# F32R distance-bias constants, a staged branch-B sub-norm, early-split spill units, and larger page pools paid for by a smaller DMA scratch

A Trainium2 kernel in Tile, reviewed for correctness before it was run.

## The reference

~~~python
import math
import jax, jax.numpy as jnp
from jax import lax
import numpy as np
D_MODEL = 1024
BATCH = 1
SEQ = 1024
DEPTH = 1
GRID_W = 64
N_MEM = 256
BRANCH_W = 256
N_BRANCH = 5
NA_HEADS = 4
NA_HD = 64
NA_KH = 8
NA_KW = 16
DA_HEADS = 4
DA_QK = 32
DA_V = 64
Q_BLOCK = 128
ALIBI_BASE = 8.0
POOL_WINDOWS = (2, 4, 8, 16)
POOL_GROUPS = 4
POOL_GC = 64
SG_CHUNK = 128
SG_GROUPS = 4
SG_GC = 64
MEM_HEADS = 4
MEM_HD = 64
N_SLABS = 15
SLAB_COLS = N_SLABS * BRANCH_W
IN_COLS = SLAB_COLS + N_BRANCH * D_MODEL
EPS = 1e-6
kernel_name = "gated_parallel_hybrid_encoder"
def rmsnorm(x, g):
    xf = x.astype(jnp.float32)
    y = xf * lax.rsqrt(jnp.mean(xf * xf, axis=-1, keepdims=True) + EPS)
    return (y * g.astype(jnp.float32)).astype(x.dtype)
def alibi_slopes(n_heads):
    return jnp.asarray(np.array([2.0 ** (-ALIBI_BASE * (h + 1) / n_heads) for h in range(n_heads)], dtype=np.float32))
def neighbourhood_attention(q, k, v, rpb):
    B, T, H, hd = q.shape
    R = T // GRID_W
    KH = min(NA_KH, R)
    rows = np.arange(R)
    rs = np.clip(rows - KH // 2, 0, R - KH)
    row_idx = rs[:, None] + np.arange(KH)[None, :]
    cols = np.arange(GRID_W)
    cs = np.clip(cols - NA_KW // 2, 0, GRID_W - NA_KW)
    col_mask = (cols[None, :] >= cs[:, None]) & (cols[None, :] < cs[:, None] + NA_KW)
    roff = row_idx - rows[:, None] + NA_KH - 1
    coff = np.clip(cols[None, :] - cols[:, None], -(NA_KW - 1), NA_KW - 1) + NA_KW - 1
    bias = rpb.astype(jnp.float32)[:, roff[:, :, None, None], coff[None, None, :, :]]
    bias = bias.transpose(0, 1, 3, 2, 4)
    qg = q.reshape(B, R, GRID_W, H, hd)
    kg = k.reshape(B, R, GRID_W, H, hd)[:, row_idx]
    vg = v.reshape(B, R, GRID_W, H, hd)[:, row_idx]
    s = jnp.einsum('brqhd,brikhd->bhrqik', qg, kg).astype(jnp.float32) * (hd ** -0.5)
    s = s + bias[None]
    s = jnp.where(jnp.asarray(col_mask)[:, None, :], s, jnp.finfo(jnp.float32).min)
    p = jax.nn.softmax(s.reshape(B, H, R, GRID_W, KH * GRID_W), axis=-1)
    p = p.reshape(B, H, R, GRID_W, KH, GRID_W)
    o = jnp.einsum('bhrqik,brikhd->brqhd', p, vg.astype(jnp.float32))
    return o.reshape(B, T, H, hd).astype(q.dtype)
def diff_attention(q, k, v, lam):
    B, T, H, _, d = q.shape
    nb = T // Q_BLOCK
    slopes = alibi_slopes(H)
    qb = q.reshape(B, nb, Q_BLOCK, H, 2, d).transpose(1, 0, 2, 3, 4, 5)
    kpos = jnp.arange(T)
    vf = v.astype(jnp.float32)
    def block(args):
        qi, start = args
        s = jnp.einsum('bqhmd,bkhmd->bhmqk', qi, k).astype(jnp.float32) * (d ** -0.5)
        qpos = start + jnp.arange(Q_BLOCK)
        dist = jnp.abs(qpos[:, None] - kpos[None, :]).astype(jnp.float32)
        s = s - slopes[None, :, None, None, None] * dist
        p = jax.nn.softmax(s, axis=-1)
        a = p[:, :, 0] - lam * p[:, :, 1]
        return jnp.einsum('bhqk,bkhe->bqhe', a, vf)
    out = lax.map(block, (qb, jnp.arange(nb) * Q_BLOCK))
    return out.transpose(1, 0, 2, 3, 4).reshape(B, T, H, v.shape[-1]).astype(q.dtype)
def multiscale_pool_mixer(xc, c_w, c_scale):
    B, T, C = xc.shape
    xf = xc.astype(jnp.float32)
    csum = jnp.concatenate([jnp.zeros((B, 1, C), jnp.float32), jnp.cumsum(xf, axis=1)], axis=1)
    t = np.arange(T)
    outs = []
    for g, w in enumerate(POOL_WINDOWS):
        lo = np.clip(t - w // 2, 0, T - 1)
        hi = np.clip(t - w // 2 + w - 1, 0, T - 1)
        cnt = jnp.asarray((hi - lo + 1).astype(np.float32))
        sl = slice(g * POOL_GC, (g + 1) * POOL_GC)
        wsum = csum[:, hi + 1, sl] - csum[:, lo, sl]
        outs.append(wsum / cnt[None, :, None] - xf[:, :, sl])
    dlt = jnp.stack(outs, axis=2)
    y = jnp.einsum('btgc,gce->btge', dlt, c_w.astype(jnp.float32)).reshape(B, T, C)
    return (y * c_scale.astype(jnp.float32)).astype(xc.dtype)
def spatial_gating(u, v, ln_g, ln_b, ws, bs):
    B, T, C = v.shape
    vf = v.astype(jnp.float32)
    mu = jnp.mean(vf, axis=-1, keepdims=True)
    var = jnp.mean((vf - mu) ** 2, axis=-1, keepdims=True)
    vn = (vf - mu) * lax.rsqrt(var + EPS) * ln_g.astype(jnp.float32) + ln_b.astype(jnp.float32)
    vc = vn.reshape(B, T // SG_CHUNK, SG_CHUNK, SG_GROUPS, SG_GC)
    mixed = jnp.einsum('gps,bnsgc->bnpgc', ws.astype(jnp.float32), vc)
    mixed = mixed + bs.astype(jnp.float32).T[None, None, :, :, None]
    return (u.astype(jnp.float32) * mixed.reshape(B, T, C)).astype(u.dtype)
def memory_attention(q, k, v):
    s = jnp.einsum('bthd,bmhd->bhtm', q, k).astype(jnp.float32) * (q.shape[-1] ** -0.5)
    p = jax.nn.softmax(s, axis=-1)
    return jnp.einsum('bhtm,bmhd->bthd', p, v.astype(jnp.float32)).astype(q.dtype)
def hybrid_layer(x, mem, layer_idx, norm_g, w_in, b_gate, a_qn_g, a_kn_g, a_rpb,
                 b_qn_g, b_kn_g, b_lam_q1, b_lam_k1, b_lam_q2, b_lam_k2, b_sub_g,
                 c_w, c_scale, d_ln_g, d_ln_b, d_ws, d_bs,
                 m_norm_g, m_wkv, m_qn_g, m_kn_g, w_branch, w_out):
    B, T, _ = x.shape
    h = rmsnorm(x, norm_g)
    proj = h @ w_in
    (a_q, a_k, a_v, a_z, b_q, b_k, b_v, b_z, c_x, c_z,
     d_u, d_v, d_z, m_q, m_z) = jnp.split(proj[..., :SLAB_COLS], N_SLABS, axis=-1)
    qa = rmsnorm(a_q.reshape(B, T, NA_HEADS, NA_HD), a_qn_g)
    ka = rmsnorm(a_k.reshape(B, T, NA_HEADS, NA_HD), a_kn_g)
    va = a_v.reshape(B, T, NA_HEADS, NA_HD)
    y_a = neighbourhood_attention(qa, ka, va, a_rpb).reshape(B, T, BRANCH_W) * jax.nn.silu(a_z)
    qb = rmsnorm(b_q.reshape(B, T, DA_HEADS, 2, DA_QK), b_qn_g)
    kb = rmsnorm(b_k.reshape(B, T, DA_HEADS, 2, DA_QK), b_kn_g)
    vb = b_v.reshape(B, T, DA_HEADS, DA_V)
    lam_init = 0.8 - 0.6 * math.exp(-0.3 * layer_idx)
    lam = (jnp.exp(jnp.sum(b_lam_q1.astype(jnp.float32) * b_lam_k1.astype(jnp.float32)))
           - jnp.exp(jnp.sum(b_lam_q2.astype(jnp.float32) * b_lam_k2.astype(jnp.float32))) + lam_init)
    ob = diff_attention(qb, kb, vb, lam)
    ob = rmsnorm(ob, b_sub_g) * (1.0 - lam_init)
    y_b = ob.reshape(B, T, BRANCH_W) * jax.nn.silu(b_z)
    y_c = multiscale_pool_mixer(c_x, c_w, c_scale) * jax.nn.silu(c_z)
    y_d = spatial_gating(jax.nn.gelu(d_u), jax.nn.gelu(d_v), d_ln_g, d_ln_b, d_ws, d_bs) * jax.nn.silu(d_z)
    mkv = rmsnorm(mem, m_norm_g) @ m_wkv
    mk, mv = jnp.split(mkv, 2, axis=-1)
    M = mem.shape[1]
    qm = rmsnorm(m_q.reshape(B, T, MEM_HEADS, MEM_HD), m_qn_g)
    km = rmsnorm(mk.reshape(B, M, MEM_HEADS, MEM_HD), m_kn_g)
    vm = mv.reshape(B, M, MEM_HEADS, MEM_HD)
    y_m = memory_attention(qm, km, vm).reshape(B, T, BRANCH_W) * jax.nn.silu(m_z)
    merged = jnp.zeros_like(x)
    for i, y in enumerate((y_a, y_b, y_c, y_d, y_m)):
        g_logit = proj[..., SLAB_COLS + i * D_MODEL: SLAB_COLS + (i + 1) * D_MODEL] + b_gate[i]
        merged = merged + jax.nn.sigmoid(g_logit.astype(jnp.float32)).astype(x.dtype) * (y @ w_branch[i])
    return x + merged @ w_out
def setup_inputs(seed: int = 0) -> dict:
    key = jax.random.key(seed)
    ks = jax.random.split(key, 32)
    f32 = jnp.float32
    L, D = DEPTH, D_MODEL
    def nrm(k, shape, scale):
        return jax.random.normal(k, shape, f32) * scale
    return {
        "x": nrm(ks[0], (BATCH, SEQ, D), 1.0),
        "mem": nrm(ks[1], (BATCH, N_MEM, D), 1.0),
        "norm_g": 1.0 + nrm(ks[2], (L, D), 0.05),
        "w_in": nrm(ks[3], (L, D, IN_COLS), D ** -0.5),
        "b_gate": nrm(ks[4], (L, N_BRANCH, D), 0.01),
        "a_qn_g": 1.0 + nrm(ks[5], (L, NA_HD), 0.05),
        "a_kn_g": 1.0 + nrm(ks[6], (L, NA_HD), 0.05),
        "a_rpb": nrm(ks[7], (L, NA_HEADS, 2 * NA_KH - 1, 2 * NA_KW - 1), 0.1),
        "b_qn_g": 1.0 + nrm(ks[8], (L, DA_QK), 0.05),
        "b_kn_g": 1.0 + nrm(ks[9], (L, DA_QK), 0.05),
        "b_lam_q1": nrm(ks[10], (L, DA_QK), 0.1),
        "b_lam_k1": nrm(ks[11], (L, DA_QK), 0.1),
        "b_lam_q2": nrm(ks[12], (L, DA_QK), 0.1),
        "b_lam_k2": nrm(ks[13], (L, DA_QK), 0.1),
        "b_sub_g": 1.0 + nrm(ks[14], (L, DA_V), 0.05),
        "c_w": nrm(ks[15], (L, POOL_GROUPS, POOL_GC, POOL_GC), POOL_GC ** -0.5),
        "c_scale": 1.0 + nrm(ks[16], (L, POOL_GROUPS * POOL_GC), 0.1),
        "d_ln_g": 1.0 + nrm(ks[17], (L, SG_GROUPS * SG_GC), 0.05),
        "d_ln_b": nrm(ks[18], (L, SG_GROUPS * SG_GC), 0.02),
        "d_ws": nrm(ks[19], (L, SG_GROUPS, SG_CHUNK, SG_CHUNK), SG_CHUNK ** -0.5),
        "d_bs": 1.0 + nrm(ks[20], (L, SG_GROUPS, SG_CHUNK), 0.01),
        "m_norm_g": 1.0 + nrm(ks[21], (L, D), 0.05),
        "m_wkv": nrm(ks[22], (L, D, 2 * BRANCH_W), D ** -0.5),
        "m_qn_g": 1.0 + nrm(ks[23], (L, MEM_HD), 0.05),
        "m_kn_g": 1.0 + nrm(ks[24], (L, MEM_HD), 0.05),
        "w_branch": nrm(ks[25], (L, N_BRANCH, BRANCH_W, D), BRANCH_W ** -0.5),
        "w_out": nrm(ks[26], (L, D, D), (2.0 * D) ** -0.5),
    }
def reference(x, mem, norm_g, w_in, b_gate, a_qn_g, a_kn_g, a_rpb,
              b_qn_g, b_kn_g, b_lam_q1, b_lam_k1, b_lam_q2, b_lam_k2, b_sub_g,
              c_w, c_scale, d_ln_g, d_ln_b, d_ws, d_bs,
              m_norm_g, m_wkv, m_qn_g, m_kn_g, w_branch, w_out):
    for l in range(DEPTH):
        x = hybrid_layer(x, mem, l, norm_g[l], w_in[l], b_gate[l], a_qn_g[l], a_kn_g[l], a_rpb[l],
                         b_qn_g[l], b_kn_g[l], b_lam_q1[l], b_lam_k1[l], b_lam_q2[l], b_lam_k2[l], b_sub_g[l],
                         c_w[l], c_scale[l], d_ln_g[l], d_ln_b[l], d_ws[l], d_bs[l],
                         m_norm_g[l], m_wkv[l], m_qn_g[l], m_kn_g[l], w_branch[l], w_out[l])
    return x
_first_inputs = setup_inputs
def setup_inputs(seed=0):
    import zlib
    import numpy as np
    out = dict(_first_inputs(seed))
    spreads = {}
    factors = {'b_gate': 8.0,
     'a_qn_g': 8.0,
     'a_kn_g': 8.0,
     'a_rpb': 8.0,
     'b_qn_g': 5.92,
     'b_kn_g': 5.71,
     'b_lam_q1': 3.606,
     'b_lam_k1': 5.92,
     'b_lam_q2': 8.0,
     'b_lam_k2': 2.718,
     'b_sub_g': 6.744,
     'c_scale': 2.908,
     'd_ln_g': 8.0,
     'd_ln_b': 8.0,
     'd_bs': 8.0,
     'm_norm_g': 8.0,
     'm_qn_g': 8.0,
     'm_kn_g': 8.0}
    for name, (base, spread) in spreads.items():
        noise = np.random.default_rng([zlib.crc32(name.encode()), seed]).standard_normal(out[name].shape)
        drawn = base * np.exp(spread * noise) if base else spread * noise
        out[name] = __import__('jax').numpy.asarray(drawn.astype(out[name].dtype))
    for name, factor in factors.items():
        out[name] = (out[name] * factor).astype(out[name].dtype)
    return out
_narrow_inputs = setup_inputs
def setup_inputs(seed=0):
    out = dict(_narrow_inputs(seed))
    wider = {'a_rpb': 8.94,
     'b_lam_q2': 12.0,
     'b_sub_g': 3.2,
     'c_scale': 3.16,
     'd_ln_g': 3.32,
     'd_ln_b': 8.17,
     'd_bs': 12.0}
    for name, times in wider.items():
        mean = out[name].mean()
        out[name] = (mean + times * (out[name] - mean)).astype(out[name].dtype)
    return out
_drawn_inputs = setup_inputs
def setup_inputs(seed=0):
    import zlib
    import numpy as np
    out = dict(_drawn_inputs(seed))
    spreads = {}
    factors = {'a_qn_g': 2.684}
    for name, (base, spread) in spreads.items():
        noise = np.random.default_rng([zlib.crc32(name.encode()), seed]).standard_normal(out[name].shape)
        drawn = base * np.exp(spread * noise) if base else spread * noise
        out[name] = __import__('jax').numpy.asarray(drawn.astype(out[name].dtype))
    for name, factor in factors.items():
        out[name] = (out[name] * factor).astype(out[name].dtype)
    return out
~~~

## The kernel before

This version passed the check below.

Parts that the change does not touch are left out, as marked.

~~~python
import math
from contextlib import ExitStack
import numpy as np
import concourse.bass as bass
import concourse.tile as tile
from concourse import mybir
from concourse.masks import make_identity
F32 = mybir.dt.float32
F32R = mybir.dt.float32r
BF16 = mybir.dt.bfloat16
I32 = mybir.dt.int32
AF = mybir.ActivationFunctionType
ALU = mybir.AluOpType
AX = mybir.AxisListType
PSUM = bass.MemoryType.PSUM
P = 128
T = 1024
D = 1024
KT = D // P
NT = T // P
BW = 256
EPS = 1e-6
NEG = -1e30
LAM_INIT = 0.8 - 0.6 * math.exp(-0.3 * 0)
SLOPES = [2.0 ** (-8.0 * (h + 1) / 4) for h in range(4)]
GELU_C = math.sqrt(2.0 / math.pi)
A_Q, A_K, A_V, A_Z, B_Q, B_K, B_V, B_Z, C_X, C_Z, D_U, D_V, D_Z, M_Q, M_Z = [i * BW for i in range(15)]
GATE0 = 15 * BW
BR_A, BR_B, BR_C, BR_D, BR_M = range(5)
Z_COL = {BR_A: A_Z, BR_B: B_Z, BR_C: C_Z, BR_D: D_Z, BR_M: M_Z}
ORDER = """
# ... lines 32 to 40 left out
ba2.2'''' s1.2.0.1 ba2.3 s1.2.1.0 ba2.3' ba2.3'' s1.2.1.1 ba2.3''' ba3.0 ba3.1 ba3.0' ba2.3'''' ba3.2 ba3.0''
ba3.0''' bs0.0 s3.1.0.0 ba3.0'''' ba3.1' ba3.1'' ba3.2' s3.1.0.1 ba3.1''' s3.1.1.0 s3.1.1.1 s2.0.0.0 ba3.1''''
ba3.2'' s2.0.0.1 ba3.2''' ba3.2'''' s2.0.1.0 ba3.3 ba3.3' s2.0.1.1 ba3.3'' s3.0.0.0 ba3.3''' ds s3.0.0.1
s3.0.1.0 dv.0 dv.1 dv.3 dv.2 s3.0.1.1 s1.1.0.0 s1.1.0.1 bs1.0 ba3.3'''' bs0.1 du.0 du.2 du.1 du.3 bs1.1 s1.1.1.0
dm mn s1.1.1.1 cl0 mn' cl1 ch0 co0 co0' ch1 mk mk' s0.0.0.0 mv s0.0.0.1 co1 s0.0.1.0 avt co1' mq.0 mq.1 mq.0'
mq.1' mq.2 mq.2' mq.3 mq.3' ma0.0 ma0.1 s0.0.1.1 ma0.0' ma0.0'' av.0.0 s0.1.0.0 s0.1.0.1 ma0.1' ma1.0 ma1.0'
ma1.0'' ma2.0 av.0.1 avx0 ma1.1 ma1.1' s0.1.1.0 ma1.1'' ma0.1'' s0.1.1.1 ma2.0' ma2.1 av.1.0 ma3.1 av.1.1 avx1 s3.3.0.0 ma2.1'
# ... lines 48 to 54 left out
aa2.1''' s4.1.1.0 aa2.1'''' aa2.2'' aa2.2''' aa2.2'''' s4.1.1.1 z4.0.0 aa2.3 aa2.3' aa2.3'' aa2.3''' aa2.3''''
at3 aa3.0 aa3.3 z4.0.1 z4.1.0 aa3.0' aa3.0'' z4.1.1 aa3.0''' aa3.0'''' aa3.1 aa3.1' aa3.1'' aa3.1''' aa3.1''''
z2.0.0 aa3.2 aa3.2' aa3.2'' aa3.2''' w3.2 aa3.3' aa3.3'' w3.1 y3 z2.0.1 z2.1.0 w3.0 z2.1.1 aa3.3''' w3.3
aa3.2'''' g3.1.0 aa3.3'''' g3.2.0 g3.1.1 g3.2.1 g3.3.0 g3.3.1 y1 g3.0.0 w1.0 g1.0.0 g3.0.1 s1.3.0.1 s1.3.1.0
s1.3.1.1 s1.3.0.0 g1.0.1 w1.1 g1.1.0 w1.2 g1.1.1 g1.2.0 w1.3 g1.3.0 w2.0 g1.3.1 g1.2.1 y2 w2.1 g2.0.1 g2.0.0
w2.2 g2.1.1 w2.3 g2.2.0 g2.2.1 y4 g2.1.0 g2.3.1 g2.3.0 w4.0 w4.1 g4.0.0 g4.0.1 g4.1.0 w4.2 g4.1.1 w4.3 g4.2.0
w0.1 g4.3.0 w0.0 g4.2.1 y0 g4.3.1 g0.0.0 g0.0.1 g0.1.0 g0.1.1 w0.3 w0.2 g0.2.0 g0.3.0 g0.2.1 g0.3.1 op0.1 op0.2
op1.3 op0.0 op0.3 op1.2 op1.1 op2.0 op1.0 op2.3 op3.2 op3.3 op2.1 op2.2 op3.1 op3.0
""".split()
class Mixer:
    def __init__(self, tc, ctx, io, out):
        self.tc, self.nc, self.io, self.out = tc, tc.nc, io, out
        pool = lambda name, bufs=1, **kw: ctx.enter_context(tc.tile_pool(name=name, bufs=bufs, **kw))
        self.cst = pool("cst")
        self.hp = pool("hp")
        self.wp = pool("wp", 2)
        self.sp = pool("stk", 4)
        self.vp = pool("vp", 2)
        self.ap_ = pool("ap", 6)
        self.pp = pool("pp", 4)
        self.btp = pool("btp", 1)
        self.tp = pool("tp", 4)
        self.fp = pool("fp", 2)
        self.rp_ = pool("rp", 2)
        self.sm = pool("sm", 4)
        self.psg = pool("psg", 2, space=PSUM)
        self.pss = pool("pss", 2, space=PSUM)
        self.pst = pool("pst", 2, space=PSUM)
        self.drp = pool("drp", space=bass.MemoryType.DRAM)
        self.n = 0
        self.tags = {}
        self.ys, self.wb, self.acc, self.done, self.mrg = {}, {}, {}, {}, []
        self.ay = None
        self.scratch()
    def nm(self, s):
        self.n += 1
        return f"{s}_{self.n}"
    def track(self, tag, t):
        self.tags[t.tensor.name if hasattr(t, "tensor") else t.name] = tag
        return t
    def in_order(self):
        seen, last = set(), {}
        for ins in self.nc.cur_bb.bb.instructions:
            for o in ins.outs:
                ap = getattr(o, "bass_ap", None)
                name = ap.tensor.name if ap is not None else None
                tag = self.tags.get(name)
                if tag is None or name in seen:
                    continue
                seen.add(name)
                prev = last.get(tag)
                if prev is not None and prev is not ins:
                    self.tc.add_manual_dep(
                        ins, prev.name,
                        mybir.DependencyInfo(mybir.DependencyClass.NoSync, mybir.DependencyReason.DATA),
                        reason="slot order")
                last[tag] = ins
    def const(self, shape, dtype, s):
        return self.cst.tile(shape, dtype, name=s, tag=s)
    def big(self, s):
        return self.track("S", self.sp.tile([P, 2 * T], F32, tag="S", name=self.nm(s)))
    def vbig(self, s):
        return self.track("V", self.vp.tile([P, 2 * T], F32, tag="V", name=self.nm(s)))
    def unit(self, s):
        return self.track("a", self.ap_.tile([P, T], F32, tag="a", name=self.nm(s)))
    def page(self, s):
        return self.track("p", self.pp.tile([P, T], F32, tag="p", name=self.nm(s)))
    def tmp(self, s="t2k"):
        return self.track("t", self.tp.tile([P, 512], F32, tag="t", name=self.nm(s)))
    def ftmp(self, s="ft"):
        return self.track("f", self.fp.tile([P, 512], F32, tag="f", name=self.nm(s)))
    def btile(self, s):
        return self.track("bt", self.btp.tile([P, 14 * 64], F32, tag="bt", name=self.nm(s)))
    def raw(self, s="raw"):
        return self.track("r", self.rp_.tile([P, 512], F32, tag="r", name=self.nm(s)))
    def small(self, n, s, dtype=F32):
        w, tag, bufs = (8, "s8", 20) if n <= 8 else (16, "s16", 8)
        return self.track(tag, self.sm.tile([P, w], dtype, tag=tag, name=self.nm(s), bufs=bufs))[:, 0:n]
    def bank(self, s="g"):
        return self.track("g", self.psg.tile([P, 512], F32, tag="g", name=self.nm(s)))
    def tbank(self, s="t"):
        return self.track("pt", self.pst.tile([P, 512], F32, tag="t", name=self.nm(s)))
    def sbank(self, s="s"):
        return self.track("s", self.pss.tile([P, T], F32, tag="s", name=self.nm(s)))
    def scratch(self):
        self.sz = {}
        self.yp = {}
        self.gs = {}
        self.ybn = [self.dram("ybn0"), self.dram("ybn1")]
        for br in range(5):
            for hf in range(2):
                self.sz[br, hf] = self.dram(f"sz{br}{hf}")
                self.yp[br, hf] = self.dram(f"yp{br}{hf}")
    def dram(self, name, shape=(P, T)):
        return self.drp.tile(list(shape), F32, name=name, tag=name)
    def rsqrt(self, ss, n, scale, eps):
# ... lines 151 to 161 left out
        return y
    def split(self, hi, lo, src):
        nc = self.nc
        nc.scalar.copy(out=hi.bitcast(F32R), in_=src)
        nc.vector.tensor_tensor(out=lo.bitcast(F32R), in0=src, in1=hi, op=ALU.subtract)
    def idents(self):
        nc, c = self.nc, self.const
        self.ident = c([P, P], F32, "ident")
        make_identity(nc, self.ident)
        self.identr = c([P, P], F32R, "identr")
        nc.vector.tensor_copy(out=self.identr, in_=self.ident)
    def setup(self):
        nc, io = self.nc, self.io
        c = self.const
        self.blk = c([P, 2], F32, "blk")
        nc.vector.memset(self.blk, 0.0)
        nc.vector.memset(self.blk[0:64, 0:1], 1.0 / 64)
        nc.vector.memset(self.blk[64:P, 1:2], 1.0 / 64)
        bc = self.btile("bc")
        cc = self.page("cc")
        nc.gpsimd.dma_start(out=cc[:, 0:384], in_=io["c_mix"])
        pv = self.page("pv")
        nc.gpsimd.dma_start(out=pv[:, 0:448], in_=io["p_vec"].partition_broadcast(P))
        self.pc = c([P, 47], F32, "pc")
        nc.gpsimd.dma_start(out=self.pc, in_=io["p_col"])
        self.ce = c([P, 32], F32, "ce")
        nc.gpsimd.dma_start(out=self.ce, in_=io["c_edge"])
        self.bg = self.pc[:, 0:40].rearrange("p (b j) -> p b j", b=5)
        self.bs, self.csc, self.gsub = self.pc[:, 40:44], self.pc[:, 44:46], self.pc[:, 46:47]
        self.cinv = self.ce.rearrange("p (h c) -> p h c", h=2)
        self.alk = bc[:, 0:128].rearrange("p (n c) -> p n c", n=NT)
        self.alq = bc[:, 128:256].rearrange("p (n c) -> p n c", n=NT)
        nc.scalar.copy(out=bc[:, 0:256], in_=cc[:, 0:256])
        self.dmat = bc[:, 256:320].bitcast(BF16)
        nc.scalar.copy(out=self.dmat, in_=cc[:, 256:384])
        self.identS = bc[:, 320:576].bitcast(BF16).rearrange("p (h c) -> p h c", h=4)
        for h in range(4):
            nc.scalar.activation(out=self.identS[:, h, :], in_=self.ident, func=AF.Copy, scale=SLOPES[h])
        def gain(o, d, name, scale):
            g = c([P, d], F32, name)
            nc.vector.scalar_tensor_tensor(out=g, in0=pv[:, o:o + d], scalar=scale, in1=pv[:, o + d:o + 2 * d],
                                           op0=ALU.mult, op1=ALU.mult)
            return g
        self.gB = gain(0, 32, "gB", 32 ** -0.5)
        self.gA = gain(64, 64, "gA", 64 ** -0.5)
        self.gM = gain(192, 64, "gM", 64 ** -0.5)
        lm = pv[:, 320:448].rearrange("p (i x d) -> p i x d", i=2, x=2)
        nc.vector.tensor_tensor(out=lm[:, :, 0, :], in0=lm[:, :, 0, :], in1=lm[:, :, 1, :], op=ALU.mult)
        ls = self.small(2, "ls")
        nc.vector.reduce_sum(out=ls, in_=lm[:, :, 0, :], axis=AX.X)
        nc.scalar.activation(out=ls, in_=ls, func=AF.Exp)
        self.neglam = c([P, 1], F32, "neglam")
        nc.vector.scalar_tensor_tensor(out=self.neglam, in0=ls[:, 1:2], scalar=-LAM_INIT, in1=ls[:, 0:1],
                                       op0=ALU.add, op1=ALU.subtract)
        nc.vector.tensor_scalar(out=self.pc[:, 0:40], in0=self.pc[:, 0:40], scalar1=0.5, scalar2=None, op0=ALU.mult)
        nc.vector.tensor_scalar(out=self.gsub, in0=self.gsub, scalar1=1.0 - LAM_INIT, scalar2=None, op0=ALU.mult)
    def norm_T(self, src, g, hi, lo):
        nc = self.nc
        st = {}
        def load(i):
            xt = st[i] = self.unit("xt")
            nc.sync.dma_start(out=xt, in_=src[i * P:(i + 1) * P, :])
        def gain():
            row = self.unit("gb")
            nc.sync.dma_start(out=row[0:1, :], in_=g.rearrange("(o d) -> o d", o=1))
            unscale = self.tmp("un")[0:1, 0:P]
            nc.vector.memset(unscale, -1.0 / 8192)
            st["g"] = self.sbank("gp")
            for q in range(2):
                nc.tensor.matmul(out=st["g"][:, q * 512:(q + 1) * 512], lhsT=unscale,
                                 rhs=row[0:1, q * 512:(q + 1) * 512], start=True, stop=True)
        def work(i):
            xt = st.pop(i)
# ... lines 235 to 238 left out
            nc.vector.scalar_tensor_tensor(out=xn, in0=xt, scalar=r, in1=st["g"], op0=ALU.mult, op1=ALU.mult)
            yield
            for q in range(2):
                ps = self.tbank("xT")
                for c in range(4):
                    k = q * 4 + c
                    nc.tensor.transpose(out=ps[:, c * P:(c + 1) * P], in_=xn[:, k * P:(k + 1) * P],
                                        identity=self.ident)
                self.split(hi[q][:, :, i * P:(i + 1) * P], lo[q][:, :, i * P:(i + 1) * P],
                           ps.rearrange("p (a b) -> p a b", a=4))
        return load, gain, work
# ... lines 250 to 259 left out
    def make_h(self):
        self.hh = [self.hp.tile([P, 4, T], F32, name=f"hh{i}", tag=f"hh{i}") for i in range(2)]
        self.hl = [self.hp.tile([P, 4, T], F32, name=f"hl{i}", tag=f"hl{i}") for i in range(2)]
# ... lines 263 to 265 left out
    def load_w(self, src, segs, whole=False):
        nc = self.nc
        wh = self.wp.tile([P, KT, 256], F32, tag="wh", name=self.nm("wh"))
        wl = self.wp.tile([P, KT, 256], F32, tag="wl", name=self.nm("wl"))
# ... lines 270 to 280 left out
        return wh, wl
    def split_w(self, hi, lo, src):
        nc = self.nc
        nc.scalar.copy(out=hi.bitcast(F32R), in_=src)
# ... lines 285 to 378 left out
    def v_prep(self, w, tp, tiles, nk, hat=None):
        ps = self.gemm_tok(w, tp, hat)
        for pr in range(2):
            self.v_split(tiles[pr][:, tp * 2:tp * 2 + 2], ps[:, :, pr * P:(pr + 1) * P])
    def v_split(self, v, src):
        nc = self.nc
        src = src.rearrange("p k (j d) -> p k j d", j=2)
# ... lines 386 to 393 left out
    def b_att(self, h, pr, v):
# ... lines 395 to 397 left out
        for qi in range(2):
# ... lines 399 to 403 left out
            for m in range(2):
                ps = self.sbank()
                for hf in range(2):
                    diag = qt // 4 == hf
                    nc.tensor.matmul(out=ps[:, hf * 512:(hf + 1) * 512], lhsT=q[0:112, m, qs].bitcast(F32R),
                                     rhs=k[0:112, m, hf * 512:(hf + 1) * 512].bitcast(F32R), start=True,
                                     stop=not diag)
                    if diag:
                        nc.tensor.matmul(out=ps[:, qs], lhsT=self.identS[:, h, :], rhs=self.dmat, start=False,
                                         stop=True)
                nc.vector.tensor_reduce(out=nmx[:, m:m + 1], in_=ps, axis=AX.X, op=ALU.max, negate=True)
                pe = self.page("pB")
                nc.scalar.activation(out=pe, in_=ps, func=AF.Exp, bias=nmx[:, m:m + 1],
# ... lines 417 to 420 left out
            nc.vector.tensor_scalar(out=r[:, 1:2], in0=r[:, 1:2], scalar1=self.neglam, scalar2=None, op0=ALU.mult)
            nc.gpsimd.tensor_scalar(out=pm[1], in0=pm[1], scalar1=r[:, 1:2], scalar2=0.0, op0=ALU.mult, op1=ALU.add)
            nc.vector.scalar_tensor_tensor(out=pm[0], in0=pm[0], scalar=r[:, 0:1], in1=pm[1], op0=ALU.mult,
                                           op1=ALU.add)
            pms.append(pm[0])
            yield
        aT = []
        for g in range(2):
            hi, lo = [self.unit("aT").rearrange("p (k c) -> p k c", k=4) for _ in range(2)]
            for qi, pm in enumerate(pms):
                pt = self.tbank("aT")
                for c in range(4):
                    kk = g * 4 + c
                    nc.tensor.transpose(out=pt[:, c * P:(c + 1) * P], in_=pm[:, kk * P:(kk + 1) * P],
                                        identity=self.ident)
                qs = slice(qi * P, (qi + 1) * P)
                self.split(hi[:, :, qs], lo[:, :, qs], pt.rearrange("p (k c) -> p k c", k=4))
            aT.append((hi, lo))
            yield
        po = self.tbank("po")
        i = 0
        for g in range(2):
            for c in range(4):
                for part in range(2):
                    nc.tensor.matmul(out=po[:, 0:256], lhsT=v[h // 2][:, g * 4 + c, h % 2, :].bitcast(F32R),
                                     rhs=aT[g][part][:, c, :].bitcast(F32R), start=(i == 0), stop=(i == 15))
                    i += 1
        self.o_out(po, 256, BR_B, h, pr * 256)
    def b_sub(self, hf, th):
        nc = self.nc
        ts = slice(th * 512, (th + 1) * 512)
        o = self.tmp("bo")
        nc.sync.dma_start(out=o, in_=self.yp[BR_B, hf][:, ts])
        sq = self.tmp("bsq")
        nc.scalar.activation(out=sq, in_=o, func=AF.Square)
        ps = self.tbank("bms")
        for t in range(4):
            nc.tensor.matmul(out=ps[:, 2 * t:2 * t + 2], lhsT=sq[:, t * P:(t + 1) * P], rhs=self.blk, start=True,
                             stop=True)
        r = self.rsqrt(ps[:, 0:8], 8, 1.0, EPS)
        pb = self.tbank("bmb")
        for t in range(4):
            rb = self.tmp("brb")[:, 0:P]
            nc.vector.tensor_copy(out=rb.rearrange("p (h c) -> p h c", h=2),
                                  in_=r[:, 2 * t:2 * t + 2].unsqueeze(2).to_broadcast([P, 2, 64]))
            nc.tensor.matmul(out=pb[:, t * P:(t + 1) * P], lhsT=rb, rhs=self.ident, start=True, stop=True)
        nc.vector.scalar_tensor_tensor(out=o, in0=o, scalar=self.gsub, in1=pb, op0=ALU.mult, op1=ALU.mult)
        nc.sync.dma_start(out=self.ybn[hf][:, ts], in_=o)
    def z_unit(self, w, br, half, th):
        nc = self.nc
        ps = self.gemm_T(w, half, th)
        t = self.ftmp("zt")
        nc.scalar.activation(out=t, in_=ps, func=AF.Tanh, scale=0.5)
        nc.vector.scalar_tensor_tensor(out=t, in0=t, scalar=1.0, in1=ps, op0=ALU.add, op1=ALU.mult)
        nc.sync.dma_start(out=self.sz[br, half][:, th * 512:(th + 1) * 512], in_=t)
    def gelu2(self, ps, dst):
        nc = self.nc
        src = self.tmp("glr")
        nc.scalar.copy(out=src, in_=ps.rearrange("p t c -> p (t c)"))
        t = self.ftmp("gl")
        nc.scalar.activation(out=t, in_=src, func=AF.Square)
        nc.vector.tensor_scalar(out=t, in0=t, scalar1=0.044715, scalar2=1.0, op0=ALU.mult, op1=ALU.add)
        nc.vector.tensor_tensor(out=t, in0=t, in1=src, op=ALU.mult)
        nc.scalar.activation(out=t, in_=t, func=AF.Tanh, scale=GELU_C)
        nc.vector.scalar_tensor_tensor(out=dst, in0=t, scalar=1.0, in1=src, op0=ALU.add, op1=ALU.mult)
    def d_setup(self):
        nc, io = self.nc, self.io
        self.lng = self.page("lng")
        nc.sync.dma_start(out=self.lng[:, 0:256], in_=io["d_ln_g"].partition_broadcast(P))
        nc.sync.dma_start(out=self.lng[:, 256:512], in_=io["d_ln_b"].partition_broadcast(P))
        self.ws = self.page("ws").rearrange("p (x g s) -> p x g s", x=2, g=4)
        r = self.tmp("wsr").rearrange("p (g s) -> p g s", g=4)
        nc.sync.dma_start(out=r, in_=io["d_ws"])
        self.split_w(self.ws[:, 0], self.ws[:, 1], r)
        self.gu = self.big("gu").rearrange("p (n c) -> p n c", n=8)
        self.gv = self.big("gv").rearrange("p (n c) -> p n c", n=8)
# ... lines 497 to 500 left out
    def d_v(self, w, tp):
# ... lines 502 to 510 left out
        for t in range(2):
            nc.vector.tensor_scalar(out=dst[:, t, :], in0=dst[:, t, :], scalar1=mv[:, t, 0:1], scalar2=r[:, t:t + 1],
                                    op0=ALU.subtract, op1=ALU.mult)
        nc.gpsimd.tensor_tensor(out=dst, in0=dst, in1=self.lng[:, 0:256].unsqueeze(1).to_broadcast([P, 2, 256]),
                                op=ALU.mult)
        nc.gpsimd.tensor_tensor(out=dst, in0=dst, in1=self.lng[:, 256:512].unsqueeze(1).to_broadcast([P, 2, 256]),
                                op=ALU.add)
        hi = self.vh[:, tp * 2:tp * 2 + 2, :]
        self.split(hi, self.vl[:, tp * 2:tp * 2 + 2, :], dst)
    def d_mix(self):
        nc = self.nc
        for g in range(4):
            cs = slice(g * 64, (g + 1) * 64)
            ps = self.bank("mix").rearrange("p (n c) -> p n c", n=8)
            wh, wl = self.ws[:, 0, g, :].bitcast(F32R), self.ws[:, 1, g, :].bitcast(F32R)
# ... lines 526 to 541 left out
    def c_load(self, w, hf):
# ... lines 543 to 545 left out
        X = self.big("cx")
# ... lines 547 to 552 left out
    def c_half(self, hf):
        nc = self.nc
        X = self.cx[hf]
        t1 = self.big("ct1")
        t2 = self.big("ct2")
        def add(dst, src, sh0, sh1, a, b, p0=0):
            nc.gpsimd.tensor_tensor(out=dst[p0:P, 16 + a:16 + b], in0=src[p0:P, 16 + a + sh0:16 + b + sh0],
                                    in1=src[p0:P, 16 + a + sh1:16 + b + sh1], op=ALU.add)
# ... lines 561 to 608 left out
    def pair_stack(self, xn, e, order):
        nc = self.nc
        G = xn.shape[1]
# ... lines 612 to 717 left out
    def a_qk(self, w, hp, tp):
# ... lines 719 to 737 left out
        for j in range(2):
# ... lines 739 to 743 left out
            self.by_cols(self.ak[j], pt, tp)
    def by_cols(self, dst, src, tp):
        for i in range(2):
            self.nc.scalar.copy(
# ... lines 748 to 766 left out
    def a_att(self, h, pr, v):
# ... lines 768 to 773 left out
        for qi in range(2):
# ... lines 775 to 793 left out
            pes.append((e, k0, k1))
            yield
        hi, lo = [self.unit("aA").rearrange("p (k c) -> p k c", k=4) for _ in range(2)]
        for qi, (e, k0, k1) in enumerate(pes):
            qs = slice(qi * P, (qi + 1) * P)
            ks = slice(k0 - u0, k1 - u0)
            pt = self.tbank("aT")
            for c in range(k1 - k0):
                nc.tensor.transpose(out=pt[:, c * P:(c + 1) * P], in_=e[:, c * P:(c + 1) * P], identity=self.ident)
            self.split(hi[:, ks, qs], lo[:, ks, qs],
                       pt[:, 0:(k1 - k0) * P].rearrange("p (k c) -> p k c", k=k1 - k0))
            yield
        po = self.tbank("ao")
        both = [(kk, 0, 256) for kk in (2 * pr, 2 * pr + 1)]
        one = [(kk, qi * P, (qi + 1) * P) for qi, kk in ((0, 2 * pr - 1), (1, 2 * pr + 2)) if u0 <= kk < u1]
        steps = [(*s, a) for s in both + one for a in (hi, lo)]
        for i, (kk, c0, c1, a) in enumerate(steps):
            nc.tensor.matmul(out=po[:, c0:c1], lhsT=v[h // 2][:, kk, j, :].bitcast(F32R),
                             rhs=a[:, kk - u0, c0:c1].bitcast(F32R), start=(i == 0), stop=(i == len(steps) - 1))
        if not self.ay:
            self.ay = [self.page("ay"), 0]
        y, n = self.ay
        rows, other = (slice(0, 64), slice(64, P)) if j == 0 else (slice(64, P), slice(0, 64))
        cols = lambda m: m.rearrange("p (r b c) -> p b r c", b=8, c=8)[:, 2 * pr:2 * pr + 2]
        pair = lambda m: m.rearrange("p (b r c) -> p b r c", b=2, c=8)
        nc.scalar.copy(out=cols(y[rows]), in_=pair(po[other, 0:256]))
        nc.vector.tensor_tensor(out=cols(y[rows]), in0=pair(po[rows, 0:256]), in1=cols(y[rows]), op=ALU.add)
        self.ay = [y, n + 1]
        if n == 7:
            nc.sync.dma_start(out=self.yp[BR_A, h // 2], in_=y)
            self.ay = None
    def y_split(self, br):
        nc = self.nc
        if len(self.ys) % 2 == 0:
            yh, yl = [[t[:, k, :] for k in range(2)] for t in
                      (self.vbig(n).rearrange("p (k t) -> p k t", k=2) for n in ("yh", "yl"))]
        else:
            yh, yl = [[self.unit(n) for _ in range(2)] for n in ("yh", "yl")]
        src = self.ybn if br == BR_B else [self.yp[br, hf] for hf in range(2)]
        for th in range(2):
            ts = slice(th * 512, (th + 1) * 512)
            for hf in range(2):
                y, z = self.tmp("yy"), self.tmp("yz")
                nc.sync.dma_start(out=y, in_=src[hf][:, ts])
                nc.sync.dma_start(out=z, in_=self.sz[br, hf][:, ts])
                nc.gpsimd.tensor_tensor(out=y, in0=y, in1=z, op=ALU.mult)
                self.split(yh[hf][:, ts], yl[hf][:, ts], y)
        self.ys[br] = yh, yl
    def load_wb(self, br, jp):
        nc = self.nc
        w = self.unit("wb").rearrange("p (x k c) -> p x k c", x=2, k=2)
        r = self.raw("wbr").rearrange("p (k c) -> p k c", k=2)
        nc.sync.dma_start(out=r, in_=self.io["w_branch"][br * BW:(br + 1) * BW, jp * 256:(jp + 1) * 256]
                          .rearrange("(k p) c -> p k c", p=P))
        self.split_w(w[:, 0], w[:, 1], r)
        self.wb[br, jp] = w
    def gate_mm(self, br, j, th, w):
        nc = self.nc
        ps = self.gemm_T(w, j % 2, th)
        tn = self.ftmp("gth")
        nc.scalar.activation(out=tn, in_=ps, func=AF.Tanh, bias=self.bg[:, br, j:j + 1], scale=0.5)
        return tn
    def gate_spill(self, br, j, th, w):
        tn = self.gate_mm(br, j, th, w)
        if (br, j) not in self.gs:
            self.gs[br, j] = self.dram(f"gs{br}{j}")
        self.nc.sync.dma_start(out=self.gs[br, j][:, th * 512:(th + 1) * 512], in_=tn)
    def gate_unit(self, br, jp, jj, w):
        nc = self.nc
        wb, y = self.wb[br, jp], self.ys[br]
        n = self.done.get((jp, jj), 0)
        self.done[jp, jj] = n + 1
        if jp not in self.acc:
            self.acc[jp] = self.big("acc").rearrange("p (j t) -> p j t", j=2)
        j = jp * 2 + jj
        cs = slice(jj * P, (jj + 1) * P)
        if w is None:
            tg = self.page("gtl")
            nc.sync.dma_start(out=tg, in_=self.gs[br, j])
        pz = self.sbank("gz")
        tns = []
        for th in range(2):
            ts = slice(th * 512, (th + 1) * 512)
            if w is not None:
                tns.append(self.gate_mm(br, j, th, w))
            i = 0
            for k in range(2):
                for a, b in ((0, 0), (1, 0), (0, 1)):
                    nc.tensor.matmul(out=pz[:, ts], lhsT=wb[:, a, k, cs].bitcast(F32R),
                                     rhs=y[b][k][:, ts].bitcast(F32R), start=(i == 0), stop=(i == 5))
                    i += 1
        whole = w is None and n < 4
        for th in range(1 if whole else 2):
            ts = slice(0, T) if whole else slice(th * 512, (th + 1) * 512)
            tn = tg[:, ts] if w is None else tns[th]
            acc = self.acc[jp][:, jj, ts]
            if n == 0:
                nc.vector.scalar_tensor_tensor(out=acc, in0=tn, scalar=1.0, in1=pz[:, ts], op0=ALU.add,
                                               op1=ALU.mult)
            else:
                nc.vector.scalar_tensor_tensor(out=tn, in0=tn, scalar=1.0, in1=pz[:, ts], op0=ALU.add,
                                               op1=ALU.mult)
                (nc.gpsimd if jj == 0 else nc.vector).tensor_tensor(out=acc, in0=acc, in1=tn, op=ALU.add)
        if self.done[jp, 0] == self.done.get((jp, 1), 0) == 5:
            self.merge(jp)
    def merge(self, jp):
        nc = self.nc
        two = lambda t: [t.rearrange("p (j t) -> p j t", j=2)[:, i, :] for i in range(2)]
        i = len(self.mrg) // 2
        if i == 0:
            mh, ml = [[self.unit(n) for _ in range(2)] for n in ("mh", "ml")]
        else:
            mh = two(self.big("mh"))
            ml = two(self.vbig("ml")) if i == 3 else [self.page("ml") for _ in range(2)]
# ... lines 908 to 927 left out
    def spec(self):
# ... lines 929 to 953 left out
        for br in range(5):
            block(f"Z{br}", full(Z_COL[br]), {f"z{br}.{b}.{a}": (lambda w, br=br, a=a, b=b: self.z_unit(w, br, a, b))
                                             for b in range(2) for a in range(2)})
            for jp in range(4):
                block(f"G{br}{jp}", full(GATE0 + br * D + jp * 256),
                      {f"s{br}.{jp}.{a}.{b}": (lambda w, br=br, jp=jp, a=a, b=b:
                                               self.gate_spill(br, jp * 2 + a, b, w))
                       for a in range(2) for b in range(2)})
        def free(t, fn):
            units[t] = (None, lambda w: fn())
        def stack2(name, s):
            setattr(self, name, [self.vbig(s).rearrange("p (k j c) -> p k j c", k=8, j=2) for _ in range(2)])
        free("id", self.idents)
        free("h", self.h_begin)
        for i in range(NT):
            free(f"ld{i}", lambda i=i: self.h_load(i))
            free(f"wk{i}", lambda i=i: self.h_work(i))
        free("gn", lambda: self.h_gain())
        free("su", self.setup)
        free("bvt", lambda: stack2("bvt", "bv"))
        free("avt", lambda: stack2("avt", "av"))
        for i in range(2):
            free(f"bst{i}", lambda i=i: self.b_stacks(i))
            free(f"avx{i}", lambda i=i: self.a_vt(i))
            free(f"ch{i}", lambda i=i: self.c_half(i))
            free(f"co{i}", lambda i=i: self.c_out(i))
            for th in range(2):
                free(f"bs{i}.{th}", lambda i=i, th=th: self.b_sub(i, th))
        for h in range(4):
            free(f"at{h}", lambda h=h: self.a_table(h))
            for pr in range(4):
                free(f"ba{h}.{pr}", lambda h=h, pr=pr: self.b_att(h, pr, self.bvt))
                free(f"aa{h}.{pr}", lambda h=h, pr=pr: self.a_att(h, pr, self.avt))
            for th in range(2):
                free(f"ma{h}.{th}", lambda h=h, th=th: self.m_att(h, th))
        free("ds", self.d_setup)
        free("dm", self.d_mix)
        free("mn", self.m_norm)
        for br in range(5):
            free(f"y{br}", lambda br=br: self.y_split(br))
            for jp in range(4):
                free(f"w{br}.{jp}", lambda br=br, jp=jp: self.load_wb(br, jp))
        self.stages = {}
        for t in units:
            n = next((n for p, n in (("bqk", 1), ("ba", 4), ("wk", 1), ("aqk", 1), ("aa", 4), ("mk", 1), ("mq", 1),
                                     ("ma", 2), ("co", 1), ("mn", 1)) if t.startswith(p)), 0)
            self.stages[t] = n
        return blocks, units
    def h_begin(self):
        self.h_load, self.h_gain, self.h_work = self.make_h()
    def run(self):
        blocks, units = self.spec()
        for t in ORDER:
            if t[0] == "g" and t != "gn":
                br, jp, jj = (int(c) for c in t[1:].split("."))
                direct = f"s{br}.{jp}.0.0" not in ORDER
                self.stages[t] = 0
                units[t] = (f"G{br}{jp}" if direct else None,
                            lambda w, br=br, jp=jp, jj=jj: self.gate_unit(br, jp, jj, w))
        last = {units[t][0]: i for i, t in enumerate(ORDER) if t in units}
        names = list(dict.fromkeys(units[t][0] for t in ORDER if t in units and units[t][0]))
        have, gens = {}, {}
        live = 0
        for i, t in enumerate(ORDER):
            self.ending = i == len(ORDER) - 1
            if t in units:
                b, fn = units[t]
                r = fn(have.get(b))
                if self.stages[t]:
                    gens[t] = r
                    next(r)
                if b is not None and last[b] == i:
                    live -= 1
            elif t != "L":
# ... lines 1028 to 1073 left out
def layout(x):
    a = {k: np.asarray(v) for k, v in x.items()}
    o = {
        "x": a["x"][0], "mem": a["mem"][0], "w_in": a["w_in"][0], "m_wkv": a["m_wkv"][0],
        "w_out": a["w_out"][0], "w_branch": a["w_branch"][0].reshape(5 * BW, D), "c_w": a["c_w"][0],
    }
    for k in ("norm_g", "d_ln_g", "d_ln_b", "m_norm_g"):
        o[k] = a[k][0]
    o["p_vec"] = np.concatenate([a[k][0] for k in ("b_qn_g", "b_kn_g", "a_qn_g", "a_kn_g", "m_qn_g", "m_kn_g",
                                                   "b_lam_q1", "b_lam_k1", "b_lam_q2", "b_lam_k2")])
    o["p_col"] = np.concatenate([a["b_gate"][0].reshape(40, P).T, a["d_bs"][0].T, a["c_scale"][0].reshape(2, P).T,
                                 np.concatenate([a["b_sub_g"][0]] * 2).reshape(P, 1)], axis=1)
    o["d_ws"] = a["d_ws"][0].transpose(2, 0, 1)
    o["a_bias"] = spread_bias(a["a_rpb"][0])
    o.update(consts())
    return {k: np.ascontiguousarray(v) for k, v in o.items()}
def kernel(**inputs):
    import concourse.bacc as _bacc
    from concourse.bass_utils import run_bass_kernel_spmd as _run
    nc = _bacc.Bacc("TRN2", target_bir_lowering=False, num_devices=1)
    arrays, io = {}, {}
    for name, a in layout(inputs).items():
        arrays[f"in_{name}_dram"] = a
        io[name] = nc.dram_tensor(f"in_{name}_dram", a.shape, mybir.dt.from_np(a.dtype), kind="ExternalInput").ap()
    out = nc.dram_tensor("out_0_dram", (T, D), F32, kind="ExternalOutput").ap()
    with tile.TileContext(nc, schedule_with_timeline_sim=True) as tc, ExitStack() as ctx:
        Mixer(tc, ctx, io, out).run()
    r = _run(nc, [arrays], core_ids=[0])
    return r.results[0]["out_0_dram"].reshape(1, T, D)
~~~

## The change

The change moves the diagonal ALiBi operands from BF16 to F32R, so that every matmul in a score group uses one operand type. It makes `b_sub` a two-stage generator, with one broadcast copy for four transposes, so that other work can sit between the statistics and the scaling. It adds units that split branch outputs and branch weights early and spill them to DRAM for `y_split` and `load_wb` to reload. Shrinking the DMA scratch to 1024 makes room for one more `ap` slot and two more `pp` slots.

~~~diff
--- before.py
+++ after.py
@@ -6,9 +6,8 @@
 from concourse import mybir
 from concourse.masks import make_identity
 F32 = mybir.dt.float32
 F32R = mybir.dt.float32r
-BF16 = mybir.dt.bfloat16
 I32 = mybir.dt.int32
 AF = mybir.ActivationFunctionType
 ALU = mybir.AluOpType
 AX = mybir.AxisListType
@@ -69,10 +68,10 @@
         self.hp = pool("hp")
         self.wp = pool("wp", 2)
         self.sp = pool("stk", 4)
         self.vp = pool("vp", 2)
-        self.ap_ = pool("ap", 6)
-        self.pp = pool("pp", 4)
+        self.ap_ = pool("ap", 7)
+        self.pp = pool("pp", 6)
         self.btp = pool("btp", 1)
         self.tp = pool("tp", 4)
         self.fp = pool("fp", 2)
         self.rp_ = pool("rp", 2)
@@ -84,8 +83,9 @@
         self.n = 0
         self.tags = {}
         self.ys, self.wb, self.acc, self.done, self.mrg = {}, {}, {}, {}, []
         self.ay = None
+        self.yx, self.wx = {}, {}
         self.scratch()
     def nm(self, s):
         self.n += 1
         return f"{s}_{self.n}"
@@ -190,12 +190,12 @@
         self.bs, self.csc, self.gsub = self.pc[:, 40:44], self.pc[:, 44:46], self.pc[:, 46:47]
         self.cinv = self.ce.rearrange("p (h c) -> p h c", h=2)
         self.alk = bc[:, 0:128].rearrange("p (n c) -> p n c", n=NT)
         self.alq = bc[:, 128:256].rearrange("p (n c) -> p n c", n=NT)
-        nc.scalar.copy(out=bc[:, 0:256], in_=cc[:, 0:256])
-        self.dmat = bc[:, 256:320].bitcast(BF16)
+        nc.scalar.copy(out=bc[:, 0:256].bitcast(F32R), in_=cc[:, 0:256])
+        self.dmat = bc[:, 256:384].bitcast(F32R)
         nc.scalar.copy(out=self.dmat, in_=cc[:, 256:384])
-        self.identS = bc[:, 320:576].bitcast(BF16).rearrange("p (h c) -> p h c", h=4)
+        self.identS = bc[:, 384:896].bitcast(F32R).rearrange("p (h c) -> p h c", h=4)
         for h in range(4):
             nc.scalar.activation(out=self.identS[:, h, :], in_=self.ident, func=AF.Copy, scale=SLOPES[h])
         def gain(o, d, name, scale):
             g = c([P, d], F32, name)
@@ -457,14 +457,15 @@
         for t in range(4):
             nc.tensor.matmul(out=ps[:, 2 * t:2 * t + 2], lhsT=sq[:, t * P:(t + 1) * P], rhs=self.blk, start=True,
                              stop=True)
         r = self.rsqrt(ps[:, 0:8], 8, 1.0, EPS)
+        rb = self.tmp("brb").rearrange("p (t c) -> p t c", t=4)
+        nc.vector.tensor_copy(out=rb.rearrange("p t (h c) -> p t h c", h=2),
+                              in_=r.rearrange("p (t h) -> p t h", t=4).unsqueeze(3).to_broadcast([P, 4, 2, 64]))
+        yield
         pb = self.tbank("bmb")
         for t in range(4):
-            rb = self.tmp("brb")[:, 0:P]
-            nc.vector.tensor_copy(out=rb.rearrange("p (h c) -> p h c", h=2),
-                                  in_=r[:, 2 * t:2 * t + 2].unsqueeze(2).to_broadcast([P, 2, 64]))
-            nc.tensor.matmul(out=pb[:, t * P:(t + 1) * P], lhsT=rb, rhs=self.ident, start=True, stop=True)
+            nc.tensor.transpose(out=pb[:, t * P:(t + 1) * P], in_=rb[:, t], identity=self.ident)
         nc.vector.scalar_tensor_tensor(out=o, in0=o, scalar=self.gsub, in1=pb, op0=ALU.mult, op1=ALU.mult)
         nc.sync.dma_start(out=self.ybn[hf][:, ts], in_=o)
     def z_unit(self, w, br, half, th):
         nc = self.nc
@@ -821,33 +822,58 @@
         self.ay = [y, n + 1]
         if n == 7:
             nc.sync.dma_start(out=self.yp[BR_A, h // 2], in_=y)
             self.ay = None
+    def y_parts(self, br, hf, ts, yh, yl):
+        nc = self.nc
+        src = self.ybn[hf] if br == BR_B else self.yp[br, hf]
+        y, z = self.tmp("yy"), self.tmp("yz")
+        nc.sync.dma_start(out=y, in_=src[:, ts])
+        nc.sync.dma_start(out=z, in_=self.sz[br, hf][:, ts])
+        nc.gpsimd.tensor_tensor(out=y, in0=y, in1=z, op=ALU.mult)
+        self.split(yh, yl, y)
+    def y_early(self, br, hf, th):
+        ts = slice(th * 512, (th + 1) * 512)
+        p = self.unit("ye").rearrange("p (x t) -> p x t", x=2)
+        self.y_parts(br, hf, ts, p[:, 0], p[:, 1])
+        if (br, hf) not in self.yx:
+            self.yx[br, hf] = self.dram(f"yx{br}{hf}", (P, 2, T))
+        self.nc.sync.dma_start(out=self.yx[br, hf][:, :, ts], in_=p)
     def y_split(self, br):
         nc = self.nc
         if len(self.ys) % 2 == 0:
             yh, yl = [[t[:, k, :] for k in range(2)] for t in
                       (self.vbig(n).rearrange("p (k t) -> p k t", k=2) for n in ("yh", "yl"))]
         else:
             yh, yl = [[self.unit(n) for _ in range(2)] for n in ("yh", "yl")]
-        src = self.ybn if br == BR_B else [self.yp[br, hf] for hf in range(2)]
+        for hf in range(2):
+            if (br, hf) in self.yx:
+                for x, t in ((0, yh[hf]), (1, yl[hf])):
+                    nc.sync.dma_start(out=t, in_=self.yx[br, hf][:, x])
         for th in range(2):
             ts = slice(th * 512, (th + 1) * 512)
             for hf in range(2):
-                y, z = self.tmp("yy"), self.tmp("yz")
-                nc.sync.dma_start(out=y, in_=src[hf][:, ts])
-                nc.sync.dma_start(out=z, in_=self.sz[br, hf][:, ts])
-                nc.gpsimd.tensor_tensor(out=y, in0=y, in1=z, op=ALU.mult)
-                self.split(yh[hf][:, ts], yl[hf][:, ts], y)
+                if (br, hf) not in self.yx:
+                    self.y_parts(br, hf, ts, yh[hf][:, ts], yl[hf][:, ts])
         self.ys[br] = yh, yl
+    def wb_early(self, br, jp):
+        w = self.unit("we")
+        self.wb_parts(br, jp, w)
+        d = self.wx[br, jp] = self.dram(f"wx{br}{jp}")
+        self.nc.sync.dma_start(out=d, in_=w)
+    def wb_parts(self, br, jp, w):
+        w = w.rearrange("p (x k c) -> p x k c", x=2, k=2)
+        r = self.raw("wbr").rearrange("p (k c) -> p k c", k=2)
+        self.nc.sync.dma_start(out=r, in_=self.io["w_branch"][br * BW:(br + 1) * BW, jp * 256:(jp + 1) * 256]
+                               .rearrange("(k p) c -> p k c", p=P))
+        self.split_w(w[:, 0], w[:, 1], r)
     def load_wb(self, br, jp):
-        nc = self.nc
-        w = self.unit("wb").rearrange("p (x k c) -> p x k c", x=2, k=2)
-        r = self.raw("wbr").rearrange("p (k c) -> p k c", k=2)
-        nc.sync.dma_start(out=r, in_=self.io["w_branch"][br * BW:(br + 1) * BW, jp * 256:(jp + 1) * 256]
-                          .rearrange("(k p) c -> p k c", p=P))
-        self.split_w(w[:, 0], w[:, 1], r)
-        self.wb[br, jp] = w
+        w = self.unit("wb")
+        if (br, jp) in self.wx:
+            self.nc.sync.dma_start(out=w, in_=self.wx[br, jp])
+        else:
+            self.wb_parts(br, jp, w)
+        self.wb[br, jp] = w.rearrange("p (x k c) -> p x k c", x=2, k=2)
     def gate_mm(self, br, j, th, w):
         nc = self.nc
         ps = self.gemm_T(w, j % 2, th)
         tn = self.ftmp("gth")
@@ -990,14 +1016,18 @@
         free("dm", self.d_mix)
         free("mn", self.m_norm)
         for br in range(5):
             free(f"y{br}", lambda br=br: self.y_split(br))
+            for hf in range(2):
+                for th in range(2):
+                    free(f"u{br}.{hf}.{th}", lambda br=br, hf=hf, th=th: self.y_early(br, hf, th))
             for jp in range(4):
+                free(f"v{br}.{jp}", lambda br=br, jp=jp: self.wb_early(br, jp))
                 free(f"w{br}.{jp}", lambda br=br, jp=jp: self.load_wb(br, jp))
         self.stages = {}
         for t in units:
             n = next((n for p, n in (("bqk", 1), ("ba", 4), ("wk", 1), ("aqk", 1), ("aa", 4), ("mk", 1), ("mq", 1),
-                                     ("ma", 2), ("co", 1), ("mn", 1)) if t.startswith(p)), 0)
+                                     ("ma", 2), ("co", 1), ("mn", 1), ("bs0", 1), ("bs1", 1)) if t.startswith(p)), 0)
             self.stages[t] = n
         return blocks, units
     def h_begin(self):
         self.h_load, self.h_gain, self.h_work = self.make_h()
@@ -1089,9 +1119,9 @@
     return {k: np.ascontiguousarray(v) for k, v in o.items()}
 def kernel(**inputs):
     import concourse.bacc as _bacc
     from concourse.bass_utils import run_bass_kernel_spmd as _run
-    nc = _bacc.Bacc("TRN2", target_bir_lowering=False, num_devices=1)
+    nc = _bacc.Bacc("TRN2", target_bir_lowering=False, num_devices=1, dynamic_dma_scratch_size=1024)
     arrays, io = {}, {}
     for name, a in layout(inputs).items():
         arrays[f"in_{name}_dram"] = a
         io[name] = nc.dram_tensor(f"in_{name}_dram", a.shape, mybir.dt.from_np(a.dtype), kind="ExternalInput").ap()
~~~

## The check

The check is the build for the chip, then a run in the instruction-level simulator with its race detector on. The run must end, and the outputs must be finite and agree with the reference within bounds. The ways it can end:

A. it passes
B. a data race: two accesses to the same memory (SBUF, PSUM or DRAM) that nothing orders, a PSUM bank conflict among them
C. a semaphore race: a wait that different increments can meet, or an increment or clear that is not ordered with a wait and can change what the wait sees
D. deadlock or hang: instructions wait on each other for ever, whether the build finds the cycle, the simulator stops, or the run times out
E. NaN or inf turns up in an output or on the way
F. wrong values: finite, but they differ from the reference by more than the check allows
G. a read of memory that was never written or still holds another tile's data, or an access out of bounds
H. the build refuses the kernel: no space, an operand or instruction that the hardware rules do not allow, or a check of the builder such as low-precision accumulation
I. the chip stops the program with an error

## The review, before the run

**SBUF space.** `ap` goes from 6 to 7 and `pp` from 4 to 6 slots of 4 KiB, which adds 12 KiB per partition.
- The visible pools come to about 207 KiB before: h 64, weights 32, stk 32, vp 16, ap 24, pp 16, bt 3.5, temporaries 16, and small tiles and constants about 3. After the change they come to about 219 KiB.
- The Trainium skill's SBUF page gives 224 KiB active less a 16 KiB descriptor scratch. With 1 KiB of scratch about 223 KiB remain, so it fits.
- The visible `gpsimd` DMAs are four row-wise 128-partition loads in `setup`. At nine descriptors per engine and side, a small ring should hold them. This relies on the builder accepting the argument.

**F32R constants.** `btile` has 14*64 = 896 columns. Positions take 0:256, `dmat` 256:384 and `identS` 384:896, so the views are disjoint and end exactly at the edge.
- All writes go out as F32R. Slopes are powers of two and distances are small integers, so rounding should not hurt.
- The diagonal matmul still has `start=False` after the F32R matmul that opened the same bank. Accumulation is unchanged.

**`load_wb`, `y_split`.** With `wx` and `yx` empty, both fall through to the old arithmetic through `wb_parts` and `y_parts`. Shapes match. The spill paths also look consistent: `p[:, 0]` and `p[:, 1]` are both written before the DMA to `yx`. Tile orders these DRAM tiles.

**`b_sub` body.** `r` has eight columns, viewed as `[P, 4, 2, 1]` and broadcast to `[P, 4, 2, 64]`. `rb` is 512 columns. The transposes equal the old products with the identity. Taken to its end, the body is right.

**Who finishes `b_sub`.** This is the place that deserves the least trust.
- The stage table gains `("bs0", 1), ("bs1", 1)`. In `run`, such a unit executes `gens[t] = r` and one `next(r)`, which stops at the new `yield`.
- The rest needs a primed token, as in `co0 co0'` or `mq.0 mq.0'`. For `ba`, four yields go with four primes.
- ORDER holds `bs0.0`, `bs1.0`, `bs0.1` and `bs1.1`, with no primed form in the lines shown. The diff does not touch ORDER: the hunks jump from line 6 to line 69 with the offset unchanged.
- The elided ORDER lines can hardly hold `bs0.0'`. In the earlier version `bs0.0` had stage 0 and never entered `gens`, so a primed token had no generator to resume, yet that version passed. For the same reason no `u` or `v` token is likely there.

So four generators start and none is visibly resumed. Everything after the `yield` is missing, including the only write of the buffer, `nc.sync.dma_start(out=self.ybn[hf][:, ts], in_=o)`. That is four missing writes, two per `ybn` tile.

The reader still runs. Token `y1` calls `y_split(BR_B)`. `(1, hf)` is not in `yx`, so `y_parts` takes `src = self.ybn[hf]` and issues `dma_start(out=y, in_=src[:, ts])` four times. Both `ybn` DRAM tiles are read with no writer. A drain at the end of the elided part of `run` would come too late, because `y1` would already have been traced.

**How it would show.** A Tile tile gets its slot at its first write, so a read of a never-written tile should be refused as such. If it reached the simulator, the read would find NaN. An assertion over unfinished generators would make it a build refusal instead. Passing would require the hidden part of `run` to resume these generators before `y1`.

**Other orderings.** The abandoned stage leaves `rb` written but unread. It and `o` and `sq` can still be released after their last traced access. No race or semaphore change follows, since Tile generates the waits.

Chances: A 6%, B 1%, C 1%, D 4%, E 14%, F 3%, G 57%, H 13%, I 1%.

Forecast: G.

## The result

The version produced NaN or inf.

~~~text
NonfiniteError: ybn0_102 has 65536 nan elements, 100%
~~~

## Why

**The fault.** The change turns `b_sub` into a generator by putting a bare `yield` between the copy into `rb` and `pb = self.tbank("bmb")`. It also adds `("bs0", 1), ("bs1", 1)` to the stage table.

In `run`, a unit with a stage count executes `gens[t] = r` and `next(r)`, so `bs0.0` now runs only to the `yield`. The second half needs a further token, the primed form. `mq.0` has `mq.0'`, and a `ba` unit, which counts four stages, appears with four primed tokens where the printed lines show it whole, as `ba2.3` does.

ORDER is not in the diff. Its printed lines hold `bs0.0`, `bs1.0`, `bs0.1` and `bs1.1` without a prime. In the earlier version these units were plain functions with stage 0, so no generator was stored that a primed token could have resumed.

Nothing printed resumes the four generators. The transposes, the final scaling and `nc.sync.dma_start(out=self.ybn[hf][:, ts], in_=o)` are never traced. That DMA is the only printed write of `ybn`.

**From there to the message.** `y1` stands in ORDER and calls `y_split(BR_B)`. No `u1.*` token is visible, so `yx` has no entry for branch B and the code goes through `y_parts`. That takes `src = self.ybn[hf]` and issues `nc.sync.dma_start(out=y, in_=src[:, ts])`.

`ybn0` is the tile for `hf` = 0, with 128 × 1024 = 131072 elements. A slice `[:, ts]` covers 128 × 512 = 65536. The message counts exactly 65536 NaN elements and calls them 100%, so it concerns one such half and not the whole tile.

The simulator fills memory that was never written with NaN, so every element of the half is NaN. `ybn0` takes over no earlier tile's slot. The failure was reported as a non-finite value.

**Repair.** None is shown. The smallest one (not run) deletes the `yield` in `b_sub` together with the two stage entries, which makes `bs*` ordinary units again. The batched copy and the transposes can stay.

Removing only the stage entries would not help. A function that contains `yield` only returns a generator when called, so with stage 0 not even its first half would run.

The other repair (not run) keeps the stage and adds `bs0.0'`, `bs0.1'`, `bs1.0'` and `bs1.1'` to ORDER, each after its own first token and before `y1`. The place matters: a unit waiting at the `yield` holds `o` and `rb`, two of the four `t` slots, so units that use `tmp` in between can run out of slots. Either one restores the missing write, so it cures the fault rather than silencing the check.

**No part in it.** The F32R constants, the larger pools, the smaller DMA scratch and the `u`/`v` spill units do not decide whether `ybn` is written.

**Not settled.** The message does not say whether the access was a read or a write, nor which `th` it was. A NaN written by `b_sub` needs a resumed generator, and no printed token provides one. The run shows that the build accepted the kernel, pool sizes included. It does not show whether later values agree with the reference or whether the rest is free of races.

## On a chip

Yes, it would do harm: branch B would load whatever bytes stand in the unwritten `ybn` DRAM tiles, and its share of the output would be wrong, or non-finite if those bytes happen to be. This rests on the code, in which no printed path writes `ybn` before `y1` reads it; no chip run is shown.

## The review in hindsight

The review named the cause: four generators started, none resumed, the only write of `ybn` lost, and `y1` reading it anyway. It then chose the wrong letter, G, and gave E 14%.

The step that failed is "A Tile tile gets its slot at its first write, so a read of a never-written tile should be refused as such." A rule about when a slot is given was taken as proof of a refusal. Here the report was of NaN and not of a refused read. Memory that was never written is filled with NaN.

The code showed what the reader finds. `self.drp.tile(list(shape), F32, name=name, tag=name)` makes `ybn0` an F32 tile in the DRAM pool `drp`, and nothing printed writes it. The NaN route was in the review's very next sentence, but only as the fallback.

## What to carry to other kernels

When a plain function gains a `yield`, count the resumptions in the schedule that drives it: every `yield` needs a token that continues past it before any reader of what the second half writes. A schedule kept as data, such as ORDER, does not change along with the function, so a diff that touches one and not the other deserves a check. To forecast the symptom, ask in which memory the unwritten bytes stand: in this run an F32 DRAM scratch tile with no writer gave NaN rather than a refused read, and the element count in the message matched the slice accessed.
